# A change to a kernel

A Trainium2 kernel in raw Bass. Each change is traced through the code before it is run; then its result is given, and at the end why.

## The inputs

From the reference program:

~~~python
D_MODEL = 1024
BATCH = 1
SEQ = 512
DEPTH = 1
DILATED_GROUPS = ((128, 1), (512, 4), (2048, 16))
N_ATT_GROUPS = 3
ATT_HEADS_PER_GROUP = 4
ATT_HEAD_DIM = 128
ATT_WIDTH = N_ATT_GROUPS * ATT_HEADS_PER_GROUP * ATT_HEAD_DIM
ATT_OUT_WIDTH = ATT_HEADS_PER_GROUP * ATT_HEAD_DIM
ATT_Q_BLOCK = 128
ROPE_THETA = 500000.0
ROPE_DIMS = ATT_HEAD_DIM // 4
MLSTM_HEADS = 4
MLSTM_WIDTH = D_MODEL
MLSTM_HEAD_DIM = MLSTM_WIDTH // MLSTM_HEADS
MLSTM_CHUNK = 64
CONV_WIDTH = 4
D_FF = ((8 * D_MODEL // 3 + 127) // 128) * 128
RMS_EPS = 1e-6
COL_SIZES = (ATT_WIDTH, ATT_WIDTH, ATT_WIDTH, 2 * MLSTM_WIDTH, MLSTM_WIDTH, MLSTM_WIDTH,
             MLSTM_HEADS, MLSTM_HEADS, D_MODEL, D_MODEL)
IN_WIDTH = 3 * ATT_WIDTH + 4 * MLSTM_WIDTH + 2 * MLSTM_HEADS + 2 * D_MODEL
DEPTH_2 = 2
N_MIXERS = 2
N_HEADS = 16
HEAD_DIM = 64
N_KV_HEADS = 4
GROUP = N_HEADS // N_KV_HEADS
IDX_HEADS = 8
IDX_DIM = 64
TOPK_MAX = 256
Q_BLOCK = 128
ROPE_THETA_2 = 10000.0
CONV_WIDTH_2 = 3
def setup_inputs(seed=0):
    out = dict(first_inputs(seed))
    for name, value in second_inputs(seed + 1).items():
        if name != "x":
            out[name + "_2"] = value
    return out
def setup_inputs(seed=0):
    import zlib
    import numpy as np
    out = dict(_drawn_inputs(seed))
    spreads = {}
    factors = {'conv_b': 8.0,
     'mlstm_i_bias': 64.0,
     'ffn2_post_g': 3.201,
     'norm1_g_2': 6.359,
     'norm2_g_2': 8.0,
     'attn_q_norm_g_2': 8.0,
     'attn_k_norm_g_2': 8.0,
     'idx_k_ln_g_2': 8.0,
     'idx_k_ln_b_2': 8.0}
    for name, (base, spread) in spreads.items():
        noise = np.random.default_rng([zlib.crc32(name.encode()), seed]).standard_normal(out[name].shape)
        drawn = base * np.exp(spread * noise) if base else spread * noise
        out[name] = __import__('jax').numpy.asarray(drawn.astype(out[name].dtype))
    for name, factor in factors.items():
        out[name] = (out[name] * factor).astype(out[name].dtype)
    return out
~~~

## The kernel

This version passes the check below. Parts that the changes do not touch are left out, as marked.

~~~python
from contextlib import ExitStack
import numpy as np
import concourse.bass as bass
from concourse import mybir
F32 = mybir.dt.float32
F32R = mybir.dt.float32r
BF16 = mybir.dt.bfloat16
I32 = mybir.dt.int32
ALU = mybir.AluOpType
ACT = mybir.ActivationFunctionType
AX = mybir.AxisListType
P = 128
T = 512
D = 1024
DK = D // P
FF = 2816
FK = FF // P
EPS = 1e-6
NEG = -3.0e38
MASKED = -1.0e30
# ... lines 21 to 32 left out
STAGES = [
# ... lines 34 to 48 left out
def constants():
# ... lines 50 to 55 left out
    near, last = np.where(d >= 0, 0.0, MASKED), np.where(d <= 0, 0.0, MASKED)
# ... lines 57 to 75 left out
    turn = np.where(np.arange(32) < 16, -1.0, 1.0)[:, None]
# ... lines 77 to 80 left out
class Tally:
# ... lines 82 to 85 left out
    def tick(self, sem, *event, n=1):
        self.count[sem] += n
        if event:
            self.mark(sem, *event)
        return self.sems[sem], n
    def mark(self, sem, *event):
        assert event not in self.value, event
        self.value[event] = (sem, self.count[sem])
    def at(self, *event):
        return ("pe", 1) if self.known is None else self.known[event]
    def here(self, sem):
        return sem, self.count[sem]
class Waits:
    def __init__(self, engine, sems):
        self.engine, self.sems, self.made = engine, sems, {}
    def wait_ge(self, sem, value):
        if self.made.get(sem, 0) < value:
            self.made[sem] = value
            self.engine.wait_ge(self.sems[sem], value)
# ... lines 105 to 136 left out
PAIRED = FK // 2
# ... lines 138 to 142 left out
SUMS = {2: 0, 1: 1, 6: 2, 7: 3}
PLAIN = {5: (0, 1), 3: (1, 1), 4: (1, 0)}
# ... lines 145 to 154 stand in the diff
def weight_chunks(A):
    out, ring, users = [], [0], {}
# ... lines 157 to 177 left out
    def swiglu(wg, wu, wd):
        for n in range(FK):
            cols(wg, n * P)
            cols(wu, n * P)
        if wd is not None:
            second(wd, FK, "F")
    def by_products(f):
        first = len(out)
        for mul, i in LOADED:
            nk = len(steps_of(i))
            if (mul, i) in KEPT:
                put([(0, factor(A, f, mul, i))], nk, 512, ("S", i - 2), first + LOADED.index(KEPT[mul, i]))
            else:
                put([(0, factor(A, f, mul, i))], nk, 512)
# ... lines 192 to 207 left out
        cols(A["w_att_branch"][0], n * P, P, 0, 4)
    for n in range(DK):
# ... lines 210 to 216 stand in the diff
        cols(w, c0)
    for c in range(8):
        cols(w, c * P)
    second(A["attn_w_out_2"][0], DK, "D")
    swiglu(A["ffn_w_gate_2"][0], A["ffn_w_up_2"][0], None)
    by_products(2)
    w = A["conv_w_in_2"][0]
    for n in range(DK):
        for j in (1, 2, 0):
            cols(w, j * D + n * P)
    second(A["conv_w_out_2"][0], DK, "K")
    swiglu(A["ffn_w_gate_2"][1], A["ffn_w_up_2"][1], None)
# ... lines 229 to 235 stand in the diff
ANGLES, SINES = F2 + 30, F2 + 42
NORMED = {1: 4.0, 2: 1.0, 3: 4.0}
GATED = {4: (0, 0), 5: (0, 1), 6: (1, 0), 7: (1, 1)}
SHIFTED = {3: (0, 0), 4: (0, 1), 5: (1, 0), 6: (1, 1)}
def raw_part(m, j):
    _, nk, n, _, _ = m["plan"][j]
    return m["RAWD"][:, j % NRAW, 0:nk, :] if n == 512 else m["RAW"][:, j % NRAW, 0:nk, 0:n]
def weight_part(m, part, j):
    _, nk, n, slot, _ = m["plan"][j]
    if n != 512:
        return m[part][:, slot, 0:nk, 0:n]
    if slot in range(NSPL):
        return m[part + "r"][:, slot, 0:nk, :]
    if slot[0] == "S":
        return m["KEPT"][:, slot[1], ("WH", "WL").index(part), 0:nk, :]
    return m[part + slot[0]][:, slot[1], 0:nk, :]
S2, A21, A11, S3, S1, A12 = 1, 2, 4, 5, 6, 7
BANK = {2: 0, 4: 0, 1: 2, 7: 2, 6: 4, 5: 6, 3: 6}
def left(m, mul):
    U8, HX = m["U8R"], m["HX"]
    return {2: (U8[:, 3], U8[:, A21]), 6: (U8[:, 0], U8[:, S2]), 5: (HX[:, 0], U8[:, A11]), 1: (HX[:, 1], U8[:, S3]),
            4: (U8[:, 2], U8[:, S1]), 3: (U8[:, 3], U8[:, A12]), 7: (U8[:, 4], U8[:, 5])}[mul]
def left_ready(f, mul, j):
# ... lines 259 to 267 stand in the diff
def two_halves(ap):
    return ap.rearrange("p (b t) -> p b t", b=2)
def modulation(layer, c):
    row = {1: 0, 2: 1, 4: 2, 5: 3}.get(c // 2)
# ... lines 272 to 275 left out
def shift_column(m, r, k):
    layer, j = SHIFTED[r]
    c = 48 * layer + 24 * j + k
    return m["MOD"][:, c:c + 1]
SMALL = dict(near=(0, 8), far=(8, 16), spread=(16, 48), moved=(48, 56), least=(56, 60), part=(60, 68), sum=(68, 72),
# ... lines 281 to 302 left out
def prob_part(m, p, e):
    W = (PAIRS[p][0] + 1) * P
# ... lines 305 to 313 left out
def tensor_program(pe, t, m):
    w, at, tick, behind = Waits(pe, t.sems), t.at, t.tick, Behind()
    PS, C, TS, SETS = m["PS"], m["C"], m["TS"], m["SETS"]
# ... lines 317 to 327 left out
        for _ in range(4):
# ... lines 329 to 345 left out
        hi, lo, name = x
# ... lines 347 to 367 left out
    def turn(r, tb):
        for h in range(2):
            b = tb + 4 * h
            w.wait_ge(*at("y", r, tb, h))
            clear(b)
            for j in range(3):
                pe.transpose(PS[:, b, j * P:(j + 1) * P], m["Y"][:, tb % 2, h, j * P:(j + 1) * P], ident)
            pe.transpose(PS[:, b, 3 * P:4 * P], m["Y"][:, tb % 2, h, 3 * P:4 * P], ident).then_inc(*tick("pe", "tr", r, tb, h))
            free[b] = ("H", r, tb, h)
    def head(r, banks):
        i0 = at_i["chunk"]
        at_i["chunk"] += len(banks)
        def part(c, t0, nt):
# ... lines 381 to 407 left out
    def down(r, x, nk):
        hi, lo, name = x
# ... lines 410 to 412 left out
        def piece(e, tb, half):
            i, ts = i0 + half * n + e, slice(tb * P, (tb + 1) * P)
# ... lines 415 to 439 left out
        for tb in range(4):
# ... lines 441 to 453 left out
        for tb in range(2):
            for h in range(2):
                free[tb + 4 * h] = ("H", r, tb, h)
    def down_by_products(r, f):
# ... lines 458 to 460 left out
        def piece(mul, i, rows):
# ... lines 462 to 465 left out
            for row in rows:
# ... lines 467 to 469 left out
                elif i == 0:
                    w.wait_ge(*at({4: "second", 3: "sum", 7: "begun"}[mul], r, row))
                for e, j in enumerate(steps_of(i)):
                    ts = slice(row * P, row * P + P)
# ... lines 474 to 476 left out
                    pe.matmul(PS[:, b, :], lo[:, j, ts], wh[:, e, :], start=False, stop=False, skip_group_check=True)
                    ins = pe.matmul(PS[:, b, :], hi[:, j, ts], wl[:, e, :], start=False, stop=j == PAIRED - 1,
                                    skip_group_check=True)
            if rows[-1] == 1:
                ins.then_inc(*tick("pe", "mm", c))
                if i == 5:
                    t.mark("pe", "product", r, mul, 1)
            elif i == 5:
                ins.then_inc(*tick("pe", "product", r, mul, rows[-1]))
# ... lines 486 to 488 left out
        for i in (0, 1):
# ... lines 490 to 499 stand in the diff
            for h in range(2):
# ... lines 501 to 507 left out
    def ffn(f, r, between=None):
        head(r, [0, 1, 2])
        for n in range(FK):
            for u in range(2):
                if at_i["chunk"] <= (F1, F2, F3, F4)[f] + 2 * n + u:
# ... lines 513 to 519 stand in the diff
    h = (HH, HL, None)
    w.wait_ge(*at("c"))
    turn_vectors(0)
    turn(0, 0)
    turn(0, 1)
# ... lines 525 to 535 left out
        for _ in range(18):
# ... lines 537 to 550 left out
        for _ in range(4):
# ... lines 552 to 557 left out
        for tb in range(3):
# ... lines 559 to 581 left out
        for tb in range(4):
# ... lines 583 to 602 left out
        for tb in range(4):
# ... lines 604 to 615 left out
        for tb in range(4):
# ... lines 617 to 624 left out
        for n, turn in enumerate(TURNS):
# ... lines 626 to 648 left out
        for _ in range(5):
# ... lines 650 to 684 left out
        for tb in range(4):
# ... lines 686 to 701 left out
        for _ in range(2):
# ... lines 703 to 706 left out
        for tb in range(3):
# ... lines 708 to 788 left out
        for tb in range(3):
# ... lines 790 to 796 left out
        for _ in range(2):
# ... lines 798 to 804 left out
        for _ in range(3):
# ... lines 806 to 808 left out
    def indexer():
        while not {("qi", 0), ("qi", 1), ("qi", 2), ("qi", 3), "wi", "ki2"} <= known:
            yield
        for tb in BLOCKS[1:]:
            W, ts = (tb + 1) * P, slice(tb * P, (tb + 1) * P)
            for hh in range(9):
                if hh < 8:
# ... lines 816 to 819 left out
                    pe.matmul(PS[:, b, 0:W], QI[r, hh // 2, ts], KI[r, 0:W], start=True, stop=True).then_inc(
# ... lines 821 to 830 left out
        for tb in range(4):
# ... lines 832 to 847 left out
        for _ in range(5):
# ... lines 849 to 855 left out
        for tb in range(3):
# ... lines 857 to 863 left out
    def scores(p):
        tb, c = pairs[p]
        W = (tb + 1) * P
# ... lines 867 to 878 left out
        tb, c = pairs[p]
# ... lines 880 to 888 left out
        tb, c = pairs[p]
# ... lines 890 to 973 left out
def scalar_program(a, t, m):
    w, at, tick, here, behind = Waits(a, t.sems), t.at, t.tick, t.here, Behind()
    PS, C, TS, SETS, NB, Y = m["PS"], m["C"], m["TS"], m["SETS"], m["NB"], m["Y"]
# ... lines 977 to 979 left out
    def act(out, of, func, *event, **k):
        return a.activation(out, of, func, **k).then_inc(*tick("act", *event))
# ... lines 982 to 985 left out
        for _ in range(4):
# ... lines 987 to 1012 left out
        for _ in range(plan[i][1] // 2):
# ... lines 1014 to 1022 left out
    def col(c):
        return NB[:, c:c + 1]
    def square_x(r, tb):
        w.wait_ge(*at("x", r, tb))
        if tb > 1:
            w.wait_ge(*at("tr", r, tb - 2, 1))
# ... lines 1029 to 1039 stand in the diff
    def high_turned(r, tb):
        ts = slice(tb * P, (tb + 1) * P)
        for h in range(2):
            w.wait_ge(*at("tr", r, tb, h))
            ps = PS[:, tb + 4 * h, :].rearrange("p (k t) -> p k t", t=P)
            if r and r not in SHIFTED:
                act(HH[:, 4 * h:4 * h + 4, ts], ps, ACT.Copy, "H", r, tb, h, "hi")
                continue
            for j in range(4):
                k, event = 4 * h + j, ("H", r, tb, h, "hi") if j == 3 else ()
                if r:
                    act(HH[:, k, ts], ps[:, j, :], ACT.Identity, *event, bias=shift_column(m, r, k))
                else:
                    act(HH[:, k, ts], ps[:, j, :], ACT.Copy, *event, scale=vec(m, "ffn1_pre_g", k))
    def down(r, nk):
# ... lines 1055 to 1062 left out
        a.activation(col(24), eps, ACT.Sqrt).then_inc(*tick("act"))
# ... lines 1064 to 1075 left out
        for tb in range(2):
# ... lines 1077 to 1086 left out
        square_x(r, 3)
        high_turned(r, 2)
        high_turned(r, 3)
    def ffn(f, r):
        head()
        base = (F1, F2, F3, F4)[f]
        for n in range(FK):
# ... lines 1094 to 1096 left out
            s = TS[:, n % 2, :]
            w.wait_ge(*at("mm", base + 2 * n))
# ... lines 1099 to 1111 stand in the diff
    def down_by_products(r, f):
        i0 = at_i["chunk"]
        at_i["chunk"] += len(LOADED)
        behind.finish()
        U8, U8R = m["U8"], m["U8R"]
        def upto(mul, i):
            highs(i0 + LOADED.index((mul, i)))
        def near(i):
            w.wait_ge(*at("mm", i0 - 1))
            act(m["HX"][:, :, pair(i), :], U8[:, A11:S3 + 1, pair(i), :], ACT.Copy, "near", f, "hi", i)
        def later(i):
            w.wait_ge(*at("mm", i0 + LOADED.index((2, i))))
            act(U8R[:, 2:4, pair(i), :], U8[:, S1:A12 + 1, pair(i), :], ACT.Copy, "later", f, "hi", i)
# ... lines 1125 to 1132 stand in the diff
                act(m["ADA"][:, row, :], PS[:, row, :], ACT.Copy, "second", r, row)
        upto(2, 1)
# ... lines 1135 to 1156 left out
        last(0)
        later(5)
        upto(5, 2)
        last(1)
        upto(5, 3)
        last(2)
        upto(5, 4)
        second()
        last(3)
        upto(1, 4)
        last(4)
        upto(4, 0)
# ... lines 1169 to 1187 stand in the diff
    a.activation(col(24), eps, ACT.Sqrt).then_inc(*tick("act"))
    square_x(0, 0)
    square_x(0, 1)
# ... lines 1191 to 1195 left out
    square_x(0, 2)
    highs(2)
    high_turned(0, 2)
    square_x(0, 3)
# ... lines 1200 to 1202 left out
    def gates():
# ... lines 1204 to 1208 left out
        w.wait_ge(*here("act"))
        act(nz, nz, ACT.Exp, scale=-1.0)
        w.wait_ge(*here("act"))
        act(nz, nz, ACT.Ln, "nz", bias=C[0:4, C_ONE:C_ONE + 1])
        for _ in range(10):
# ... lines 1214 to 1216 left out
        for _ in range(6):
# ... lines 1218 to 1231 left out
        for _ in range(3):
# ... lines 1233 to 1264 left out
    def attention(hd, s, tok):
# ... lines 1266 to 1271 left out
        for tb in range(4):
# ... lines 1273 to 1284 left out
        part = small(m, "part")
        w.wait_ge(*at("part in", hd))
# ... lines 1287 to 1291 left out
        for n, turn in enumerate(TURNS):
# ... lines 1293 to 1307 left out
        for _ in range(5):
# ... lines 1309 to 1354 left out
        for _ in range(2):
# ... lines 1356 to 1385 left out
    first = [SETS[:, 0, 8, :], m["FG"][:, 0:T], m["FG"][:, T:2 * T]]
# ... lines 1387 to 1451 left out
        for _ in range(2):
# ... lines 1453 to 1457 left out
        for _ in range(3):
# ... lines 1459 to 1461 left out
    def indexer():
        while not {("qi", 0), ("qi", 1), ("qi", 2), ("qi", 3), "wi", "ki2"} <= known:
            yield
        rel, last = 0, None
        for tb in BLOCKS[1:]:
            W = (tb + 1) * P
            for hh in range(9):
                if hh < 8:
                    b = take_s()
                    w.wait_ge(*at("is", tb, hh))
                    if rel > 1:
                        w.wait_ge(*at("idx", tb if hh > 1 else last, (hh - 2) % 8))
# ... lines 1474 to 1477 left out
            last = tb
# ... lines 1479 to 1497 left out
        for _ in range(5):
            yield
        yield from rope(j, ("k", c))
        for _ in range(4):
# ... lines 1502 to 1524 left out
        tb, c = pairs[p]
# ... lines 1526 to 1529 left out
    def turned(p):
        W = (pairs[p][0] + 1) * P
# ... lines 1532 to 1617 left out
def vector_program(v, t, m):
    w, at, tick, here, behind = Waits(v, t.sems), t.at, t.tick, t.here, Behind()
    PS, C, TS, SETS, NB, Y, GP, GN = (m[n] for n in ("PS", "C", "TS", "SETS", "NB", "Y", "GP", "GN"))
# ... lines 1621 to 1623 left out
    def tt(out, x, y, op, *event):
        return v.tensor_tensor(out, x, y, op).then_inc(*tick("dve", *event))
    def ts(out, x, s1, s2, op0, op1, *event):
        return v.tensor_scalar(out, x, s1, s2, op0, op1).then_inc(*tick("dve", *event))
    def ts1(out, x, s1, op0, *event):
        return v.tensor_scalar(out, x, s1, None, op0).then_inc(*tick("dve", *event))
    def stt(out, x, s, y, op0, op1, *event):
        return v.scalar_tensor_tensor(out, x, s, y, op0, op1).then_inc(*tick("dve", *event))
    def copy(out, x, *event):
        return v.tensor_copy(out, x).then_inc(*tick("dve", *event))
    def recip(out, x, *event):
        return v.reciprocal(out, x).then_inc(*tick("dve", *event))
    def done():
        w.wait_ge(*here("dve"))
# ... lines 1638 to 1641 left out
        for _ in range(4):
# ... lines 1643 to 1667 left out
        for _ in range(plan[i][1] // 2):
# ... lines 1669 to 1682 left out
    def col(c):
        return NB[:, c:c + 1]
    def half_x(tb, h):
        return X[:, tb, h * 512:(h + 1) * 512]
    def tiles(r):
        T0, T1, GA = m["T0"], m["T1t"], m["GB" if r == 5 else "GA"]
        if r in GATED and r != 5:
            w.wait_ge(*at("gp", r))
# ... lines 1691 to 1699 left out
    def first_half(r):
        tiles(r)
        w.wait_ge(*at("gp", r))
        if r in NORMED:
            w.wait_ge(*at("fs", r, 0, 3))
            ts(NB[:, 4:8], NB[:, 0:4], NORMED[r] / D, NORMED[r] * EPS, ALU.mult, ALU.add, "fs bias", r)
        done()
        for tb in range(4):
# ... lines 1708 to 1713 left out
    def add(r, tb):
        if r in NORMED:
            w.wait_ge(*at("fs", r, 1, tb))
            tt(PS[:, 4 + tb, :], PS[:, 4 + tb, :], GP[:, 1, :], ALU.mult)
            w.wait_ge(*at("fstd", r, tb))
# ... lines 1719 to 1772 left out
        for tb in range(2):
# ... lines 1774 to 1783 left out
    def angles():
# ... lines 1785 to 1812 left out
        ts(m["COS"], pf, SIN_MAX, -SIN_MAX, ALU.min, ALU.max)
# ... lines 1814 to 1816 left out
        ts(m["SIN"], ang, SIN_MAX, -SIN_MAX, ALU.min, ALU.max, "angles")
    def ffn(f, r, between=None):
        head()
        base = (F1, F2, F3, F4)[f]
        for n in range(FK):
            for u in range(2):
                if at_i["chunk"] <= base + 2 * n + u:
                    fm()
# ... lines 1825 to 1831 stand in the diff
                if n % 2:
                    done()
                    tt(U8[:, S2, j, :], U8[:, S1, j, :], U8[:, A12, j, :], ALU.subtract)
                    tt(U8[:, S1, j, :], U8[:, S1, j, :], U8[:, A21, j, :], ALU.subtract)
                    done()
                    tt(U8[:, S3, j, :], U8[:, A12, j, :], U8[:, S1, j, :], ALU.subtract, "sums", f, j)
                    low_part(U8R[:, S2:A21 + 1, j, :], U8[:, S2:A21 + 1, j, :], U8R[:, 0:4:3, j, :], ("U", f, "hi", j), "U", f, j)
                continue
            if n > 1:
                w.wait_ge(*at("U", f, "hi", n - 2))
            tt(p, s, PS[:, bu, :], ALU.mult, "p", f, n)
            t.mark("dve", "ev", base + 2 * n + 1)
# ... lines 1844 to 1850 stand in the diff
    U8, U8R, E = m["U8"], m["U8R"], m["ADA"]
    def down_by_products(r, f):
        i0 = at_i["chunk"]
        at_i["chunk"] += len(LOADED)
# ... lines 1855 to 1861 stand in the diff
        def later(i):
            low_part(U8R[:, S1:A12 + 1, pair(i), :], U8[:, S1:A12 + 1, pair(i), :], U8R[:, 2:4, pair(i), :],
                     ("later", f, "hi", i), "later", f, i)
        def scaled(b, h):
# ... lines 1866 to 1871 stand in the diff
                w.wait_ge(*at("second", r, row))
                tt(E[:, row, :], E[:, row, :], PS[:, 6 + row, :], ALU.add, "sum", r, row)
        def taken_from_first():
            w.wait_ge(*at("product", r, 1, 1))
            done()
            for row in range(2):
                tt(E[:, row, :], PS[:, 2 + row, :], E[:, row, :], ALU.subtract, "difference", r, row)
        def onto_sixth():
            w.wait_ge(*at("gp", r))
            w.wait_ge(*at("product", r, 6, 1))
            done()
            for row in range(2):
                tt(PS[:, 4 + row, :], PS[:, 4 + row, :], E[:, row, :], ALU.add, "with six", r, row)
        def last(i):
# ... lines 1886 to 1894 stand in the diff
        upto(2, 2)
# ... lines 1896 to 1900 left out
        if r == 5:
            w.wait_ge(*at("gp", r))
# ... lines 1903 to 1919 left out
        last(0)
        upto(5, 2)
        later(5)
        upto(1, 2)
# ... lines 1924 to 1929 stand in the diff
        last(3)
# ... lines 1931 to 1933 left out
        last(4)
        upto(4, 1)
        taken_from_first()
# ... lines 1937 to 1975 stand in the diff
        if r == 7:
# ... lines 1977 to 2020 left out
        for _ in range(4):
# ... lines 2022 to 2026 left out
        for _ in range(4):
# ... lines 2028 to 2037 left out
        for _ in range(9):
# ... lines 2039 to 2048 left out
        for _ in range(3):
# ... lines 2050 to 2075 left out
    def attention(hd, s, tok):
# ... lines 2077 to 2079 left out
        moved, part, lowest = small(m, "moved"), small(m, "part"), small(m, "least")
# ... lines 2081 to 2117 left out
        w.wait_ge(*at("part", hd))
# ... lines 2119 to 2142 left out
        for tb in range(4):
# ... lines 2144 to 2162 left out
        for _ in range(5):
# ... lines 2164 to 2210 left out
        for _ in range(2):
# ... lines 2212 to 2224 left out
        for tb in range(3):
# ... lines 2226 to 2254 left out
    first = [SETS[:, 0, 8, :], m["FG"][:, 0:T], m["FG"][:, T:2 * T]]
    for n in range(DK):
        i, _ = side_fm()
# ... lines 2258 to 2264 left out
        i, _ = side_fm()
# ... lines 2266 to 2328 left out
        for _ in range(2):
# ... lines 2330 to 2338 left out
        for _ in range(3):
# ... lines 2340 to 2353 left out
        for tb in BLOCKS[1:]:
# ... lines 2355 to 2371 left out
    def choose():
        for tb in BLOCKS[1:]:
# ... lines 2374 to 2386 left out
            v.tensor_scalar(gt, sc, thr, None, ALU.is_gt, ALU.add, accum_out=cnt).then_inc(*tick("dve"))
# ... lines 2388 to 2427 left out
        for _ in range(5):
# ... lines 2429 to 2441 left out
    def probs(p):
        tb, c = pairs[p]
        W = (tb + 1) * P
        w.wait_ge(*at("rq done", c // 4))
        for e in range(2):
# ... lines 2447 to 2450 left out
            v.tensor_scalar(prob_part(m, p, e)[0], PS[:, 2 + e, 0:W], m["RQ"][:, col_:col_ + 1], None, ALU.mult, ALU.min,
                            accum_out=least(m, p, e)).then_inc(*tick("dve", "scored", p, e))
# ... lines 2453 to 2521 left out
        for _ in range(2):
# ... lines 2523 to 2549 left out
def pool_program(g, t, m):
    w, at, tick, here, behind = Waits(g, t.sems), t.at, t.tick, t.here, Behind()
    TS, A, VS, ADA, ASUM, CA = m["TS"], m["A"], m["VS"], m["ADA"], m["ASUM"], m["CA"]
    at_i = dict(loaded=0)
    def tt(out, x, y, op, *event):
        return g.tensor_tensor(out, x, y, op).then_inc(*tick("pool", *event))
# ... lines 2556 to 2565 left out
    def ada_sums(first, last):
        for a in range(first, last):
            for k in range(8):
                i = 8 * a + k
                src = ADA[:, i % 2, :]
                load_ada(i)
                load_ada(i + 1)
                w.wait_ge(*at("ada in", i))
                w.wait_ge(*at("ca"))
                if k == 0:
                    if a:
                        w.wait_ge(*at("ada mod", a - 1))
                        if modulation(0, (a - 1) % 12)[1] is not None:
                            w.wait_ge(*at("row", a - 1))
                    ts1(ASUM[:, :], src, CA[:, 0:1], ALU.mult, "ada step", i)
                else:
                    ts1(src, src, CA[:, k:k + 1], ALU.mult)
                    w.wait_ge(*here("pool"))
                    tt(ASUM[:, :], ASUM[:, :], src, ALU.add, "ada step", i)
            t.mark("pool", "ada sum", a)
            half, row = modulation(a // 12, a % 12)
            if row is not None:
                w.wait_ge(*at("ada mod", a))
                g.dma_start(m["rows"][row:row + 1, half * 512:(half + 1) * 512], ASUM[0:1, :]).then_inc(
                    *tick("row", "row", a, n=16))
    for s in range(1, 4):
        row = 0
        for j, (name, n) in enumerate(STAGES[s]):
            last = ("vs", s) if j == len(STAGES[s]) - 1 else ()
            if n == 1:
                g.dma_start(VS[row:row + 1, s, 0:64], A[name]).then_inc(*tick(f"vs{s}", n=16))
                g.dma_start(VS[row:row + 1, s, 64:128], A[name]).then_inc(*tick(f"vs{s}", *last, n=16))
            else:
                g.dma_start(VS[row:row + n, s, :], rows(A[name])).then_inc(*tick(f"vs{s}", *last, n=16))
# ... lines 2600 to 2602 left out
    ada_sums(0, 1)
    g.dma_start(m["C"][:, C_LOW:C_N], m["cst"][:, C_LOW:C_N]).then_inc(*tick("c2", "c2", n=16))
    ada_sums(1, 5)
    w.wait_ge(*at("mm", F1 + 62))
# ... lines 2607 to 2613 stand in the diff
    w.wait_ge(*at("mm", DSA - 1))
    cosT = m["COS"]
# ... lines 2616 to 2618 left out
    at_i.update(chunk=DSA + 3, split=DSA + 5, slow=False)
    plan = m["plan"]
    def lows(upto):
        while at_i["split"] <= upto:
            j = at_i["split"]
            at_i["split"] += 1
            if j in ON_POOL:
                w.wait_ge(*at("hi", j))
                tt(weight_part(m, "WL", j), raw_part(m, j), weight_part(m, "WH", j).bitcast(F32), ALU.subtract, "lo", j)
# ... lines 2628 to 2631 left out
        for _ in range(plan[i][1] // 2):
# ... lines 2633 to 2657 left out
        for _ in range(2):
# ... lines 2659 to 2661 left out
        for _ in range(3):
# ... lines 2663 to 2673 left out
        for _ in range(5):
# ... lines 2675 to 2702 left out
    for tile, n in ((k_tile, 2), (q_tile, 8)):
        for c in range(n):
            fm()
            gen = tile(c, take_x())
            next(gen)
            behind.work.append(gen)
# ... lines 2709 to 2721 stand in the diff
    def copy(k, ap):
        g.dma_start(sum_of(A, f, k), ap).then_inc(*tick(f"made{k // 3}", "made", f, k, "copied", n=16))
    def add(k, ap, *event):
# ... lines 2725 to 2742 stand in the diff
    if len(ap.shape) == 2:
        return ap.rearrange("a (r c) -> (a r) c", c=P)
    return ap.rearrange("a j (r c) -> (a j r) c", c=P)
def sync_program(sp, t, m):
    w, at, tick = Waits(sp, t.sems), t.at, t.tick
    A, VS, RAW, plan = m["A"], m["VS"], m["RAW"], m["plan"]
    def load(j):
# ... lines 2750 to 2756 stand in the diff
            k = ap.shape[1]
            out = raw_part(m, j) if n == 512 else RAW[:, j % NRAW, 0:nk, c0:c0 + k]
            sp.dma_start(out, ap if len(ap.shape) == 3 else ap.rearrange("(k p) n -> p k n", p=P)).then_inc(
                *tick(f"raw{j % NRAW}", *(("raw", j) if e == len(pieces) - 1 else ()), n=16))
    def all_tokens(name, r, out, row):
        sp.dma_start(out.rearrange("p h n -> p (h n)"), row.to_broadcast([P, D])).then_inc(*tick(name, name, r, n=16))
    def norm_gain(r, out):
        layer, j = SHIFTED[r]
        all_tokens("ga", r, out, A[("norm1_g_2", "norm2_g_2")[j]][layer:layer + 1, :])
    def tiles(r):
        if r in NORMED:
            all_tokens("gp", r, m["GP"], A[{1: "ffn1_post_g", 2: "mix_post_g", 3: "ffn2_post_g"}[r]])
# ... lines 2769 to 2777 left out
        if r in SHIFTED:
# ... lines 2779 to 2786 left out
            all_tokens("t1", r, m["T1t"], A["ada_b_2"][layer:layer + 1, c:c + D])
            if r != 5:
                norm_gain(r, m["GA"])
        elif r in NORMED:
# ... lines 2791 to 2798 left out
    sp.dma_start(m["X"][:, 2, :], A["x"][0, 2 * P:3 * P, :]).then_inc(*tick("x2", "x", 0, 2, n=16))
    load(2)
# ... lines 2801 to 2807 stand in the diff
            tiles(1)
        if j == BR2 + 8:
            w.wait_ge(*at("ML", 7))
# ... lines 2811 to 2817 stand in the diff
            w.wait_ge(*at("mask", BLOCKS[3]))
            tiles(4)
        if j == F3 + 49:
            w.wait_ge(*at("y", 4, 3, 1))
            w.wait_ge(*at("U", 2, PAIRED - 1))
            tiles(5)
        if j == COUT + 4:
            w.wait_ge(*at("y", 5, 3, 1))
            w.wait_ge(*at("CV", DK - 1))
            tiles(6)
        if j == F4 + 49:
            w.wait_ge(*at("y", 6, 3, 1))
            w.wait_ge(*at("U", 3, PAIRED - 1))
            tiles(7)
    def store(event, tb, h, *last):
        w.wait_ge(*at(*event))
        sp.dma_start(m["out"][0, tb * P:(tb + 1) * P, h * 512:(h + 1) * 512],
                     m["X"][:, tb, h * 512:(h + 1) * 512]).then_inc(*tick("out", *last, n=16))
    for tb in range(2):
        store(("part", 7, tb, 0), tb, 0)
    for tb in range(2):
        store(("x", 7, tb), tb, 1)
    for tb in range(2, 4):
# ... lines 2841 to 2844 left out
def build(nc, A, out, cst, cs_tab, fm_tab):
    with ExitStack() as ctx:
        base = 16512
        top = [base]
        def at(name, shape, dt, off):
            return nc.alloc_sbuf_tensor_at(name, shape, dt, offset=off)
# ... lines 2851 to 2857 left out
        mem = {}
        mem["X"] = new("X", [P, 4, D])
        ho = top[0]
# ... lines 2861 to 2902 left out
        over("U8", [P, 8, PAIRED, 256], F32, 0)
# ... lines 2904 to 2910 stand in the diff
            over("WH" + name, [P, 4, 2, 512], F32R, hi)
# ... lines 2912 to 2928 left out
        mem["NB"] = new("NB", [P, 25])
# ... lines 2930 to 2936 left out
        mem["FB"] = new("FB", [36, 1])
# ... lines 2938 to 2944 stand in the diff
        names = ["pe", "act", "dve", "pool", "c", "c2", "x0", "x1", "x2", "x3", "vs0", "vs1", "vs2", "vs3", "ib", "cs", "fm", "move", "pos", "out",
                 "ada0", "ada1", "made0", "made1", "rot0", "rot1", "row", "gp", "gn", "t0", "t1", "ga"] + [f"raw{i}" for i in range(NRAW)]
        sems = {n: ctx.enter_context(nc.semaphore(f"s_{n}")) for n in names}
# ... lines 2948 to 2991 left out
~~~

## The check

Each version is built for the chip and then run in the instruction-level simulator with its race detector on. The run must end, and the outputs must be finite and agree with the reference within bounds. A version can fail by a data race, a semaphore race, a deadlock, NaN or inf, wrong values, a read of memory that it has not written, or a refusal by the build. The simulator fills memory that was never written with NaN and refuses most reads of bytes that still belong to an earlier tile.

## Change 1, to the kernel above

~~~diff
--- before.py
+++ after.py
@@ -145,10 +145,10 @@
 def steps_of(i):
     return range(2 * i, min(2 * i + 2, PAIRED))
 def quarter(A, f, half, column):
-    w = A["ffn_w_down_2"][f - 2].rearrange("(j b p) n -> p j b n", b=2, p=P)
+    w = (A["ffn_w_down_2"][f - 2] if f > 1 else A["ffn2_w_down"][0]).rearrange("(j b p) n -> p j b n", b=2, p=P)
     return w[:, :, half, 512 * column:512 * column + 512]
 def sum_of(A, f, k):
-    return A["sums"][f - 2][k].rearrange("(j p) n -> p j n", p=P)
+    return A["sums"][f - 1][k].rearrange("(j p) n -> p j n", p=P)
 def factor(A, f, mul, i):
     ap = sum_of(A, f, SUMS[mul]) if mul in SUMS else quarter(A, f, *PLAIN[mul])
     return ap[:, 2 * i:2 * i + len(steps_of(i)), :]
@@ -210,7 +210,8 @@
         cols(w, 9736 + n * P)
         cols(A["w_mlstm_branch"][0], n * P)
     second(A["w_out"][0], DK, "W")
-    swiglu(A["ffn2_w_gate"][0], A["ffn2_w_up"][0], A["ffn2_w_down"][0])
+    swiglu(A["ffn2_w_gate"][0], A["ffn2_w_up"][0], None)
+    by_products(1)
     w = A["attn_w_in_2"][0]
     cols(w, 2048, 72)
     for c0 in (1536, 1664, 1792, 1920, 1280, 1408, 1024, 1152):
@@ -229,7 +230,7 @@
     by_products(3)
     return out
 F1, MIX, BR1, BR2, WOUT, F2, DSA, DOUT, F3, CONV, COUT, F4, CHUNKS = (
-    0, 66, 135, 151, 167, 175, 241, 258, 266, 352, 376, 384, 470)
+    0, 66, 135, 151, 167, 175, 261, 278, 286, 372, 396, 404, 490)
 ON_POOL = range(DSA + 5, DOUT + 2)
 FLUSH = (list(range(F1 + 8, F1 + 40, 7)) + list(range(MIX + 6, BR1 + 1, 7)) + [BR1 + 9, BR2 + 2, BR2 + 9]
          + list(range(F2 + 3, F2 + 40, 7)))
@@ -259,9 +260,11 @@
     if mul in (2, 6):
         return "U", f, j
     return {5: "near", 1: "near", 4: "later", 3: "later", 7: "last"}[mul], f, j // 2
-def fourth_sum(m, i):
+def fourth_sum(m, f, i):
+    if f == 1:
+        return m["TS"][:, 8:9, 0:256] if i == 5 else m["S4"][:, 2 * i:2 * i + 2, :]
     if i == 5:
-        return m["S4"][:, :, :]
+        return m["S4"][:, 0:1, :]
     return two_halves(m["ADA"][:, i, :] if i < 2 else (m["ASUM"][:, :], m["COS"], m["TS"][:, 8, :])[i - 2])
 def pair(i):
     return slice(2 * i, 2 * i + len(steps_of(i)))
@@ -490,10 +493,12 @@
             piece(7, i, (0, 1))
         for i in range(2, 6):
             piece(7, i, (0,))
-            if r < 7 and i in (3, 5):
+            if r in (5,) and i in (3, 5):
                 turn(r, i // 4)
         for i in range(2, 6):
             piece(7, i, (1,))
+            if r == 3 and i in (3, 5):
+                turn(r, i // 4)
         for b in range(8):
             free.pop(b, None)
         for tb in range(2):
@@ -513,7 +518,7 @@
                     fm(h, (2 * n) % 4 + u)
             if between and n == 3:
                 between()
-        if f > 1:
+        if f:
             down_by_products(r + 1, f)
         else:
             down(r + 1, (m["UH"], m["UL"], ("U", f)), FK)
@@ -1029,11 +1034,17 @@
         act(Y[:, tb % 2, :, :], X[:, tb, :].rearrange("p (h n) -> p h n", h=2), ACT.Square, accum_out=col(16 + tb))
         w.wait_ge(*here("act"))
         act(col(20 + tb), col(16 + tb), ACT.Sqrt, "xstd", r, tb, bias=eps, scale=1.0 / D)
+    def square_of(r, part, tb, b):
+        if (part, tb) != (0, 0):
+            w.wait_ge(*here("act"))
+        act(TS[:, 8, :], PS[:, b, :], ACT.Square, "fs", r, part, tb, accum_out=col(8 * part + tb))
     def square_f(r, tb):
         w.wait_ge(*at("f", r, 1, tb))
         if tb:
             w.wait_ge(*at("fs", r, 1, tb - 1))
         act(TS[:, 8, :], PS[:, 4 + tb, :], ACT.Square, "fs", r, 1, tb, accum_out=col(8 + tb))
+        deviation(r, tb)
+    def deviation(r, tb):
         w.wait_ge(*at("fs bias", r))
         w.wait_ge(*here("act"))
         act(col(12 + tb), col(8 + tb), ACT.Sqrt, "fstd", r, tb, bias=col(4 + tb), scale=NORMED[r] / D)
@@ -1099,13 +1110,13 @@
             if n > 1:
                 w.wait_ge(*at("p", f, n - 2))
             act(s, PS[:, (2 * n) % 4, :], ACT.Silu, "ev", base + 2 * n)
-            if f < 2:
+            if f == 0:
                 w.wait_ge(*at("p", f, n))
                 act(m["UH"][:, n, :], TS[:, 2 + n % 2, :], ACT.Copy, "U", f, "hi", n)
             elif n % 2:
                 w.wait_ge(*at("sums", f, n // 2))
                 act(m["U8R"][:, 0:4:3, n // 2, :], m["U8"][:, S2:A21 + 1, n // 2, :], ACT.Copy, "U", f, "hi", n // 2)
-        if f < 2:
+        if f == 0:
             down(r + 1, FK)
         else:
             down_by_products(r + 1, f)
@@ -1125,8 +1136,10 @@
         def last(i):
             w.wait_ge(*at("fourth", f, i))
             w.wait_ge(*at("mm", i0 + LOADED.index((5, i))))
-            act(U8R[:, 4, pair(i), :], fourth_sum(m, i), ACT.Copy, "last", f, "hi", i)
+            act(U8R[:, 4, pair(i), :], fourth_sum(m, f, i), ACT.Copy, "last", f, "hi", i)
         def second():
+            if r in SHIFTED:
+                w.wait_ge(*at("tiles", r))
             w.wait_ge(*at("last", f, 1))
             w.wait_ge(*at("product", r, 2, 1))
             for row in range(2):
@@ -1169,19 +1182,37 @@
         last(5)
         upto(4, 2)
         a.activation(col(24), eps, ACT.Sqrt).then_inc(*tick("act"))
+        if r in NORMED:
+            upto(3, 2)
+            w.wait_ge(*at("last", f, 5))
+            w.wait_ge(*at("product", r, 4, 1))
+            square_of(r, 0, 0, 0)
+            square_of(r, 0, 1, 1)
         upto(7, 1)
         w.wait_ge(*at("last", f, 5))
         highs(i0 + len(LOADED) + 0)
         if r == 7:
             return
+        if r in NORMED:
+            w.wait_ge(*at("product", r, 3, 1))
+            square_of(r, 0, 2, 6)
+            square_of(r, 0, 3, 7)
+            for row in range(2):
+                w.wait_ge(*at("whole", r, row))
+                square_of(r, 1, row, 4 + row)
+                deviation(r, row)
         square_x(r, 0)
         square_x(r, 1)
         highs(i0 + len(LOADED) + 1)
         high_turned(r, 0)
         highs(i0 + len(LOADED) + 2)
         high_turned(r, 1)
-        square_x(r, 2)
-        square_x(r, 3)
+        for row in range(2):
+            if r in NORMED:
+                w.wait_ge(*at("product", r, 7, row))
+                square_of(r, 1, 2 + row, 2 + row)
+                deviation(r, 2 + row)
+            square_x(r, 2 + row)
         high_turned(r, 2)
         high_turned(r, 3)
     w.wait_ge(*at("c"))
@@ -1825,7 +1856,9 @@
             bu, s, p = (2 * n) % 4 + 1, TS[:, n % 2, :], TS[:, 2 + n % 2, :]
             w.wait_ge(*at("ev", base + 2 * n))
             w.wait_ge(*at("mm", base + 2 * n + 1))
-            if f > 1:
+            if f:
+                if between and n == 3:
+                    between()
                 j, out = n // 2, U8[:, S1:A12 + 1, n // 2, :] if n % 2 else U8[:, A21:A11 + 1:2, n // 2, :]
                 tt(out, two_halves(s), two_halves(PS[:, bu, :]), ALU.mult, "p", f, n)
                 t.mark("dve", "ev", base + 2 * n + 1)
@@ -1844,7 +1877,7 @@
             low_part(m["UL"][:, n, :], p, m["UH"][:, n, :], ("U", f, "hi", n), "U", f, n)
             if between and n == 3:
                 between()
-        if f < 2:
+        if f == 0:
             down(r + 1, FK)
         else:
             down_by_products(r + 1, f)
@@ -1855,7 +1888,11 @@
         behind.finish()
         def upto(mul, i):
             lows(i0 + LOADED.index((mul, i)))
+        def fourth(i):
+            tt(fourth_sum(m, f, i), U8[:, A11, pair(i), :], U8[:, S3, pair(i), :], ALU.subtract, "fourth", f, i)
         def near(i):
+            if f == 1:
+                fourth(i)
             w.wait_ge(*at("fourth", f, i))
             low_part(U8R[:, A11:S3 + 1, pair(i), :], U8[:, A11:S3 + 1, pair(i), :], m["HX"][:, :, pair(i), :],
                      ("near", f, "hi", i), "near", f, i)
@@ -1866,6 +1903,14 @@
             return tt(PS[:, b, :], PS[:, b, :], GP[:, h, :], ALU.mult)
         def onto(tb, h, b, *event):
             tt(half_x(tb, h), half_x(tb, h), PS[:, b, :], ALU.add, *event)
+        def normed_onto(tb, h0, b0, h1, b1):
+            w.wait_ge(*at("fs", r, 1, tb))
+            scaled(b1, h1)
+            w.wait_ge(*at("fstd", r, tb))
+            recip(col(12 + tb), col(12 + tb))
+            done()
+            stt(half_x(tb, h0), PS[:, b0, :], col(12 + tb), half_x(tb, h0), ALU.mult, ALU.add)
+            stt(half_x(tb, h1), PS[:, b1, :], col(12 + tb), half_x(tb, h1), ALU.mult, ALU.add, "x", r, tb)
         def fifth_added():
             w.wait_ge(*at("product", r, 5, 1))
             for row in range(2):
@@ -1886,9 +1931,10 @@
             w.wait_ge(*at("last", f, "hi", i))
             w.wait_ge(*at("mm", i0 + LOADED.index((1, i))))
             w.wait_ge(*at("fourth", f, i))
-            tt(U8R[:, S3, pair(i), :], fourth_sum(m, i), U8R[:, A11, pair(i), :].bitcast(F32), ALU.subtract, "last", f, i)
-        done()
-        tt(fourth_sum(m, 5), U8[:, A11, pair(5), :], U8[:, S3, pair(5), :], ALU.subtract, "fourth", f, 5)
+            tt(U8R[:, S3, pair(i), :], fourth_sum(m, f, i), U8R[:, A11, pair(i), :].bitcast(F32), ALU.subtract, "last", f, i)
+        done()
+        if f > 1:
+            fourth(5)
         upto(2, 1)
         near(0)
         upto(6, 1)
@@ -1924,6 +1970,7 @@
         last(1)
         upto(7, 3)
         tiles(r)
+        t.mark("dve", "tiles", r)
         upto(1, 3)
         last(2)
         upto(5, 5)
@@ -1937,39 +1984,64 @@
         last(5)
         upto(4, 2)
         upto(4, 3)
-        onto_sixth()
-        upto(4, 4)
-        done()
-        for row in range(2):
-            scaled(4 + row, 1)
-        upto(4, 5)
-        done()
-        for row in range(2):
-            onto(row, 1, 4 + row)
+        if r in NORMED:
+            w.wait_ge(*at("gp", r))
+        else:
+            onto_sixth()
+            upto(4, 4)
+            done()
+            for row in range(2):
+                scaled(4 + row, 1)
+            upto(4, 5)
+            done()
+            for row in range(2):
+                onto(row, 1, 4 + row)
         upto(3, 1)
         w.wait_ge(*at("product", r, 4, 1))
         for row in range(2):
             tt(PS[:, 2 + row, :], PS[:, row, :], E[:, row, :], ALU.add, "begun", r, row)
         upto(3, 2)
         done()
+        if r in NORMED:
+            upto(3, 3)
         for row in range(2):
+            if r in NORMED:
+                w.wait_ge(*at("fs", r, 0, row))
             scaled(row, 0)
         upto(3, 4)
         done()
-        for row in range(2):
-            onto(row, 0, row, "part", r, row, 0)
+        if r not in NORMED:
+            for row in range(2):
+                onto(row, 0, row, "part", r, row, 0)
         upto(7, 1)
         w.wait_ge(*at("product", r, 3, 1))
-        for row in range(2):
-            scaled(6 + row, 1)
-        done()
-        for row in range(2):
-            onto(row, 1, 6 + row, "x", r, row)
-        for row in range(2):
-            onto(2 + row, 1, 6 + row, "part", r, 2 + row, 1)
+        if r in NORMED:
+            for row in range(2):
+                tt(E[:, row, :], E[:, row, :], PS[:, 6 + row, :], ALU.add)
+            w.wait_ge(*at("product", r, 6, 1))
+            for row in range(2):
+                done()
+                tt(PS[:, 4 + row, :], PS[:, 4 + row, :], E[:, row, :], ALU.add, "whole", r, row)
+            w.wait_ge(*at("fs", r, 0, 3))
+            ts(NB[:, 4:8], NB[:, 0:4], NORMED[r] / D, NORMED[r] * EPS, ALU.mult, ALU.add, "fs bias", r)
+            for row in range(2):
+                normed_onto(row, 0, row, 1, 4 + row)
+            for row in range(2):
+                scaled(6 + row, 1)
+        else:
+            for row in range(2):
+                scaled(6 + row, 1)
+            done()
+            for row in range(2):
+                onto(row, 1, 6 + row, "x", r, row)
+            for row in range(2):
+                onto(2 + row, 1, 6 + row, "part", r, 2 + row, 1)
         lows(i0 + len(LOADED) - 1)
         def seventh(row):
             w.wait_ge(*at("product", r, 7, row))
+            if r in NORMED:
+                normed_onto(2 + row, 1, 6 + row, 0, 2 + row)
+                return
             scaled(2 + row, 0)
             done()
             onto(2 + row, 0, 2 + row, "x", r, 2 + row)
@@ -2607,7 +2679,12 @@
     g.dma_start(m["CS1"][0:32, :], m["cs_tab"]).then_inc(*tick("cs", "cs", n=16))
     g.dma_start(m["FMT"][:, :], m["fm_tab"][:, 0:3 * T]).then_inc(*tick("fm", "fm", n=16))
     g.dma_start(m["MOVE"][:, :], m["fm_tab"][:, 3 * T:4 * T]).then_inc(*tick("move", "move", n=16))
-    ada_sums(5, 20)
+    ada_sums(5, 8)
+    first_sums = make_sums(g, tick, lambda *event: w.wait_ge(*at(*event)), A, 1)
+    for a in range(8, 20):
+        if a % 2 == 0:
+            next(first_sums)
+        ada_sums(a, a + 1)
     w.wait_ge(*at("y", 2, 3, 1))
     g.dma_start(m["POSI"][:, :], A["positions_2"][0:1, :].to_broadcast([P, T])).then_inc(*tick("pos", "pos", n=16))
     ada_sums(20, 24)
@@ -2709,13 +2786,15 @@
             if (tile, c) == (q_tile, 3):
                 behind.work.append(early())
     behind.finish()
+    next(first_sums, None)
     for f in (2, 3):
-        make_sums(g, tick, lambda *event: w.wait_ge(*at(*event)), A, f)
+        for _ in make_sums(g, tick, lambda *event: w.wait_ge(*at(*event)), A, f):
+            pass
     U8 = m["U8"]
     def fourth_sums(f):
         for i in range(5):
             w.wait_ge(*at("sums", f, 2 * i + 1))
-            tt(fourth_sum(m, i), U8[:, A11, pair(i), :], U8[:, S3, pair(i), :], ALU.subtract, "fourth", f, i)
+            tt(fourth_sum(m, f, i), U8[:, A11, pair(i), :], U8[:, S3, pair(i), :], ALU.subtract, "fourth", f, i)
     fourth_sums(2)
     fourth_sums(3)
 def make_sums(g, tick, wait, A, f):
@@ -2725,18 +2804,24 @@
         g.dma_start(sum_of(A, f, k), ap, accum_op=ALU.add).then_inc(*tick(f"made{k // 3}", "made", f, k, *event, n=16))
     copy(0, quarter(A, f, 0, 0))
     copy(3, quarter(A, f, 0, 0))
+    yield
     wait("made", f, 0, "copied")
     add(0, quarter(A, f, 1, 0))
     wait("made", f, 3, "copied")
     add(3, quarter(A, f, 0, 1))
+    yield
     wait("made", f, 0)
     copy(1, sum_of(A, f, 0))
+    yield
     wait("made", f, 1, "copied")
     add(1, quarter(A, f, 0, 1))
+    yield
     wait("made", f, 1)
     copy(2, sum_of(A, f, 1))
+    yield
     wait("made", f, 2, "copied")
     add(2, quarter(A, f, 1, 1))
+    yield
     wait("made", f, 2)
     wait("made", f, 3)
 def rows(ap):
@@ -2750,7 +2835,7 @@
         pieces, nk, n, _, _ = plan[j]
         if j >= NRAW:
             w.wait_ge(*at("lo", j - NRAW))
-        for f, first in ((2, F3 + 2 * FK), (3, F4 + 2 * FK)):
+        for f, first in ((1, F2 + 2 * FK), (2, F3 + 2 * FK), (3, F4 + 2 * FK)):
             if 0 <= j - first < len(LOADED) and LOADED[j - first][0] in SUMS:
                 w.wait_ge(*at("made", f, SUMS[LOADED[j - first][0]]))
         for e, (c0, ap) in enumerate(pieces):
@@ -2801,7 +2886,7 @@
     sp.dma_start(m["X"][:, 3, :], A["x"][0, 3 * P:4 * P, :]).then_inc(*tick("x3", "x", 0, 3, n=16))
     for j in range(3, CHUNKS):
         load(j)
-        if j == F3 + 2 * FK + 8:
+        if j == F3 + 2 * FK + 11:
             w.wait_ge(*at("gate", 5))
             norm_gain(5, m["GB"])
         if j == F1 + 20:
@@ -2811,7 +2896,7 @@
             tiles(2)
         if j == F2 + 49:
             w.wait_ge(*at("y", 2, 3, 1))
-            w.wait_ge(*at("U", 1, FK - 1))
+            w.wait_ge(*at("U", 1, PAIRED - 1))
             w.wait_ge(*at("angles"))
             tiles(3)
         if j == DOUT + 3:
@@ -2904,7 +2989,7 @@
         over("U8R", [P, 8, PAIRED, 256], F32R, 0)
         over("KEPT", [P, 4, 2, 2, 512], F32R, 0)
         mem["HX"] = at("HX", [P, 2, PAIRED, 256], F32R, ho)
-        mem["S4"] = at("S4", [P, 1, 256], F32, ho + 2 * 4 * PAIRED * 256)
+        mem["S4"] = at("S4", [P, 10, 256], F32, ho + 2 * 4 * PAIRED * 256)
         over("CVH", [P, 8, T], F32R, 0)
         over("CVL", [P, 8, T], F32R, 16384)
         for name, hi, lo in (("F", 0, 45056), ("W", 16384, 32768), ("D", 0, 16384), ("K", 32768, 49152)):
@@ -2938,7 +3023,7 @@
         mem["PS"] = ctx.enter_context(nc.psum_tensor("PS", [P, 8, 512], F32))
         mem["rows"] = nc.dram_tensor("mod_rows", (8, D), F32, kind="Internal").ap()
         A = dict(A, sums=[[nc.dram_tensor(f"sum{f}{k}", (PAIRED * P, 512), F32, kind="Internal").ap() for k in range(4)]
-                          for f in (2, 3)])
+                          for f in (1, 2, 3)])
         mem["A"], mem["out"], mem["cst"], mem["cs_tab"], mem["fm_tab"] = A, out, cst, cs_tab, fm_tab
         mem["plan"] = weight_chunks(A)
         assert len(mem["plan"]) == CHUNKS
~~~

### Trace

1. Hunks in order.
 - `quarter`/`sum_of`: f=1 uses `ffn2_w_down`; sums index f-1.
 - plan: FFN 2's down weights become 42 product chunks; constants move by 20.
 - `fourth_sum`: f=1 in S4 and TS row 8.
 - PE: for r=3 turns go in the row-1 loop of mul 7; f=1 takes `down_by_products`.
 - ACT: `square_of`, `deviation`, f tests, "tiles" wait, squares on banks 0,1,6,7,4,5,2,3.
 - DVE: `between` in the U8 branch, `fourth`, `normed_onto`, "tiles" mark, normed branches on E and banks 0-7.
 - Pool: `make_sums` becomes a generator among `ada_sums`.
 - Sync: "made" wait for f=1, `norm_gain(5)` 3 chunks later, "U",1,PAIRED-1.
 - build: S4 of 10 rows, a third set of sums.

2. Chunk counts. FK=22, so gate and up take 44. F3 to CONV was 352-266=86, so LOADED has 42 entries. F2=175, 175+86=261=DSA, +17=278, +8=286, +86=372, +24=396, +8=404, +86=490. `assert len(mem["plan"]) == CHUNKS` holds.

3. Shapes of `fourth_sum`. PAIRED=11; `pair(0)`=0:2 against `S4[:, 0:2, :]`, `pair(4)`=8:10 against S4 rows 8:10, `pair(5)`=10:11 against `TS[:, 8:9, 0:256]`, all [P,k,256]. For f>1, `S4[:, 0:1, :]` at i=5 is the former tile. Matches.

4. S4 bytes. HX takes 2·11·256·4=22528 per partition; S4 adds 10·256·4=10240, ending at ho+32768. HH and HL of [P,8,512] fp32 would be 2·16384=32768; their allocation is left out. Can S4 overwrite HL while gate/up matmuls read it? The first `fourth(0)` comes after DVE's wait at n=21 on `at("mm", base + 2 * n + 1)`, the last such matmul, and matmuls complete in order. Closed.

5. `near(i)` for f=1: `fourth(i)` reads U8 A11 and S3, then `w.wait_ge(*at("fourth", f, i))` precedes the `low_part` that overwrites them. The reads see finished "sums" because `done()` stands before. ACT's `last` and DVE's `last` both wait "fourth". HX is written by ACT behind mm i0-1.

6. TS row 8. Does the square's scratch output destroy the fourth sum of i=5? ACT waits `at("last", f, 5)` before `square_of(r, 0, 0, 0)`, and DVE's "last" itself waits "last hi". Both readers are done.

7. E is ADA, which Pool fills in `ada_sums(20, 24)` after y 2. Could ACT's "second" write it while Pool still works? FLUSH has 5 entries in F1, 9 in MIX, 4 in BR, 6 in F2 (3,10,...,38), 24 in all, one per `a`; the last is F2+38. If each serves one sum, as the count suggests, PE has consumed sum 23 before products at F2+44, and `second` waits product 2. The consuming lines are left out; the printed count orders it. The new `at("tiles", r)` wait also holds ACT's `second` behind DVE's `tiles(r)`.

8. That wait: DVE marks tiles after `upto(7, 3)`; ACT reaches `second` after `upto(5, 4)`. DVE's earlier work needs ACT highs up to (7,3). The LOADED order is left out, but nothing printed puts (7,3) beyond (5,4). Sync issues tiles(3) at F2+49, five chunks into the products, and `norm_gain(5, ...)` at the eleventh, both before (7,3) can load. No printed cycle.

9. Pool generator. Nexts at a=8,10,12,14,16,18: six, against six yields; copy 2's add is issued at the sixth. `next(first_sums, None)` later makes the final waits, before f=2 increments made0 or made1. Within made0 each operation is issued after the former count is awaited. Does Sync's wait for ("made",1,k) hang? All increments are issued before Pool's wait for y 2. Closed.

10. In the `if f:` branch DVE's `between` at n=3 stands after waits for ev and mm and before the product. The bank is held, because "ev" for that chunk is marked later. PE calls it after the n=3 chunks, so the mm wait is met first. Sync's waits on "angles" and ("U",1,10) have their marks.

11. Normed arithmetic. "begun" gives banks 2,3 = bank row + E. The new branch makes E += bank 6+row, then bank 4+row += E, which equals the old sum of sixth product, E and third bank. Half sums: cols 0,1 from banks 0,1; cols 2,3 from banks 6,7; cols 8,9 from 4,5; cols 10,11 from 2,3. `fs bias` scales by 4/D with 4·EPS, and `deviation` adds col 8+tb times 4/D. Each row's two halves appear once. GP halves: `scaled(row,0)`, bank 4+row with 1, bank 6+row with 1, bank 2+row with 0. Correct.

12. Orders around the squares. `scaled(row, 0)` waits fs r,0,row. `whole` follows `done()`, product 3 and product 6. `scaled(6+row,1)` follows the wait for fs r,0,3. `normed_onto` waits fs r,1,tb before scaling b1, waits fstd before `recip`, then `done()` before both stt. Each stt has one PSUM tensor and one SBUF tensor; legal.

13. Read against read: "begun" on DVE reads banks 0,1 and ACT squares read them too, both behind product 4 only. Likewise bank 6+row behind product 3. No write is involved, so no bytes can differ by order, yet the Trainium skill's PSUM page counts two readers of one bank and quadrant as a collision. Whether the race detector flags two reads is not shown. This is a possible failure.

14. Cycles. DVE `upto(3,3)` precedes its fs wait; ACT supplies (3,3) after its squares of banks 0,1, which wait only product 4 and last 5. DVE has passed (3,2) by then and product 4 needs nothing later. Next: ACT whole(0) → square → fs bias → fstd; DVE issues both wholes and fs bias before waiting fs r,1,0. No cycle.

15. Turns. PE's turn(3,0) and (3,1) need y(3,0), y(3,1). ACT squares bank 2 after `high_turned(r, 1)`, which needs turn(3,1), hence y(3,1) from DVE before `seventh(0)` blocks. The order is left out, but for r=5 the turns come before product 7 row 0 finishes, which already forces y 0 and y 1 ahead of `seventh(0)`. Banks 0,4,1,5 have had their last reads before event x.

16. Weighing. No certain fault appears. The riskiest new accesses are the ACT squares of banks 0,1,6,7 beside DVE reads; `scaled` behind the "fs" waits closes every write against them, leaving only the read pairs. A pass is expected, with a data-race report on a bank conflict as the main alternative.

Verdict before the run: it passes the check (chance of passing: 70 in 100).

### Result

The version failed with a data race.

~~~text
PsumBankConflict: PSUM bank conflict (core 0): Activation READ(PS) and the earlier DVE READ(PS) both use PSUM bank 0, partitions 0-31, and nothing orders them: the earlier instruction is DVE instruction #967 and engine Activation is only synchronized with DVE instructions through #964.
Prior Instruction I-7325 : DVE TensorTensor wait:S[s_pe]>=420 out=[dt.float32@PS_set+1024:[[4096, 128], [1, 512]]] in=[dt.float32@PS_set:[[4096, 128], [1, 512]], dt.float32@ADA_119_set:[[1024, 128], [1, 512]]] op=AluOpType.add  update:S[s_dve]++1
Current Instruction I-3969 : ACT Activation wait:S[s_dve]>=960 out=[dt.float32@TS_117_set+4096:[[4608, 128], [1, 512]], dt.float32@NB_121_set:[[25, 128], [1, 1]]] in=[dt.float32@PS_set:[[4096, 128], [1, 512]], 0, 1, 0] func=ActivationFunctionType.Square  update:S[s_act]++1
~~~

## Trying a fix

Step 13 found it: DVE #967 is "begun" reading bank 0 behind s_pe>=420, the Activation is `square_of(r, 0, 0, 0)`, covered by s_dve only through #964. ACT must wait for "begun", and for a new event on the bank 6 and 7 reads.

~~~diff
--- before.py
+++ after.py
@@ -1187,4 +1187,5 @@
             w.wait_ge(*at("last", f, 5))
             w.wait_ge(*at("product", r, 4, 1))
+            w.wait_ge(*at("begun", r, 1))
             square_of(r, 0, 0, 0)
             square_of(r, 0, 1, 1)
@@ -1196,4 +1197,5 @@
         if r in NORMED:
             w.wait_ge(*at("product", r, 3, 1))
+            w.wait_ge(*at("third taken", r, 1))
             square_of(r, 0, 2, 6)
             square_of(r, 0, 3, 7)
@@ -2018,5 +2020,5 @@
         if r in NORMED:
             for row in range(2):
-                tt(E[:, row, :], E[:, row, :], PS[:, 6 + row, :], ALU.add)
+                tt(E[:, row, :], E[:, row, :], PS[:, 6 + row, :], ALU.add, "third taken", r, row)
             w.wait_ge(*at("product", r, 6, 1))
             for row in range(2):
~~~

Row 1's event follows row 0's on DVE, so one wait covers each pair of banks. DVE reaches "begun" with highs that ACT's `upto(3, 2)` supplies, and the second event after ACT's `upto(7, 1)` and the first two squares, so no cycle appears. The waits add no ticks. The later squares already wait for "whole" or product 7. The remaining risk is a fault hidden behind this one, in left-out buffers or numerical bounds. Chance of passing: 80 in 100.

The patched version passed the check.

The pass confirms that waits on the DVE events remove the reported conflict; the patched version was not run on a chip. The patch cures the fault. It orders slightly more than the banks require: the square of bank 0 now waits for row 1's `begun` read too, and that of bank 6 for row 1's "third taken". The bank 6 and 7 hunks were never reported or tested alone, so their need rests on the code, in which the body of `highs` is left out. The fix's argument against a cycle also rests on left-out lines, namely `highs`, VectorE's `lows` and the order of `LOADED`; the pass shows that the run ends.

## Why change 1 failed

The deciding rule is in the Trainium skill's PSUM page, and the message confirms it: two engines must not access one bank and quadrant together, reads against reads included. Before the change no ACT square read banks 0 and 1 beside `begun`; `square_f` read banks 4 to 7 behind `at("f", r, 1, tb)`.

A chip is exposed too: the page measured such reads as `PSUM_COLLISION`, mostly with wrong data. Whether these two overlap there was not run.

The trace in hindsight. Step 13 found the reported pair and the bank 6 and 7 pair, but left them as "a possible failure". Its clause "so no bytes can differ by order" is false under the very page it cites: colliding readers mostly get wrong data. "Whether the race detector flags two reads is not shown" was left standing against a stated hardware rule, and step 16 then set a pass above it.

The printed code was enough to expect the fault. Both engines wait for product 4, and no printed ACT wait before the first square names a DVE event from `begun` on. The body behind `upto(3, 2)` is left out; the message settles that it adds none.

Step 16 also says `scaled` behind "fs" closes every write against the squares. Those waits close the later writes, and the `whole` and product waits close the earlier ones, but none of them orders the reported reads. The counts recheck: 42 product chunks, 24 FLUSH entries, six yields.

Step 15 has a false reason. For r=5, `turn(r, 1)` follows `piece(7, 5, (0,))`, whose last matmul signals product 7 row 0, so the old order forces only y 0 ahead of `seventh(0)`, not y 1. Its conclusion of no deadlock still holds, since the patched version passes with these lines.

To carry over. When a change makes one engine access a PSUM bank and quadrant that another engine also accesses, reads included, look for an order between the two accesses, direct or through a third engine. A shared producer does not give that order, and two engines' reads of one bank and quadrant at the same time collide.
